# A change to a kernel

A Trainium2 kernel in raw Bass. Each change is traced through the code before it is run; then its result is given, and at the end why.

## The inputs

From the reference program:

~~~python
D_MODEL = 1024
BATCH = 1
SEQ = 1024
DEPTH = 1
DEC_BATCH = 8
DEC_SEQ = 1
PAST_LEN = 8192
PAGE_SIZE = 128
LRU_W = D_MODEL
LRU_HEADS = 16
LRU_BLOCK = LRU_W // LRU_HEADS
LRU_C = 8.0
CONV_W = 4
SSD_INNER = D_MODEL
SSD_HEADS = 16
SSD_HEAD_DIM = SSD_INNER // SSD_HEADS
SSD_GROUPS = 2
SSD_STATE = 128
SSD_CHUNK = 128
SSD_CONV_DIM = SSD_INNER + 2 * SSD_GROUPS * SSD_STATE
MIX_W = LRU_W + SSD_INNER
IN_COLS = 2 * LRU_W + SSD_INNER + SSD_CONV_DIM + SSD_HEADS
SPLITS = (LRU_W, 2 * LRU_W, 2 * LRU_W + SSD_INNER, 2 * LRU_W + SSD_INNER + SSD_CONV_DIM)
N_EXPERT_GROUPS = 4
EXPERTS_PER_GROUP = 8
N_EXPERTS = N_EXPERT_GROUPS * EXPERTS_PER_GROUP
TOP_K = 2
D_FF_EXPERT = D_MODEL // 2
MOE_BLOCK = 128
N_MOD = 6
LN_EPS = 1e-5
RMS_EPS = 1e-6
kernel_name = 'hymba_rglru_ssd_hmoe_step'
~~~

The reference program's inputs, by name, type and shape:

~~~text
x_prompt: float32 [1, 1024, 1024]
x_sample: float32 [8, 1, 1024]
c_prompt: float32 [1, 1024]
c_sample: float32 [8, 1024]
state_lru_conv: float32 [1, 8, 3, 1024]
state_lru_h: float32 [1, 8, 1024]
state_ssd_conv: float32 [1, 8, 3, 1536]
state_ssd: float32 [1, 8, 16, 64, 128]
w_ada: float32 [1, 1024, 6144]
b_ada: float32 [1, 6144]
w_in: float32 [1, 1024, 4624]
lru_conv_w: float32 [1, 4, 1024]
lru_conv_b: float32 [1, 1024]
lru_wa: float32 [1, 16, 64, 64]
lru_ba: float32 [1, 16, 64]
lru_wx: float32 [1, 16, 64, 64]
lru_bx: float32 [1, 16, 64]
lru_lambda: float32 [1, 1024]
lru_norm_g: float32 [1, 1024]
ssd_conv_w: float32 [1, 4, 1536]
ssd_conv_b: float32 [1, 1536]
ssd_dt_bias: float32 [1, 16]
ssd_a_log: float32 [1, 16]
ssd_d: float32 [1, 16]
ssd_norm_g: float32 [1, 1024]
w_out: float32 [1, 2048, 1024]
ln1_g: float32 [1, 1024]
ln1_b: float32 [1, 1024]
w_rg: float32 [1, 1024, 4]
b_rg: float32 [1, 4]
w_re: float32 [1, 1024, 32]
b_re: float32 [1, 32]
w_gate: float32 [1, 32, 1024, 512]
w_up: float32 [1, 32, 1024, 512]
w_down: float32 [1, 32, 512, 1024]
ln2_g: float32 [1, 1024]
ln2_b: float32 [1, 1024]
~~~

## The kernel

This version passes the check below. Parts that the changes do not touch are left out, as marked.

~~~python
from contextlib import ExitStack
import numpy as np
import concourse.bass as bass
from concourse import mybir
F32 = mybir.dt.float32
F32R = mybir.dt.float32r
I32 = mybir.dt.int32
U32 = mybir.dt.uint32
ALU = mybir.AluOpType
ACT = mybir.ActivationFunctionType
AX = mybir.AxisListType
P = 128
D = 1024
KT = D // P
SEQ = 1024
NT = SEQ // P
DEC = 8
CONV = 4
HEADS = 16
HD = 64
STATE = 128
XBC = D + 4 * STATE
XT = XBC // P
COL_G, COL_Z, COL_XBC = D, 2 * D, 3 * D
COL_DT = COL_XBC + XBC
# ... lines 26 to 32 left out
TE = SEQ + DEC * CONV
CH = TE // 3
S0 = SEQ + CONV - 1
# ... lines 36 to 38 left out
LRU_C = 8.0
class Chain:
    def __init__(self, eng, sem, base=0):
        self.eng, self.sem, self.base, self.n = eng, sem, base, 0
# ... lines 43 to 46 left out
def build_step(nc, x_prompt, x_sample, c_prompt, c_sample, state_lru_conv, state_lru_h, state_ssd_conv,
               state_ssd, w_ada, b_ada, w_in, lru_conv_w, lru_conv_b, lru_wa, lru_ba, lru_wx, lru_bx,
# ... lines 49 to 57 left out
    with ctx:
# ... lines 59 to 62 left out
        x_d = dram("x_d", [KT, P, TE])
        z_d = dram("z_d", [KT, P, TE])
        y_d = dram("y_d", [2 * KT, P, SEQ])
        acs_d = dram("acs_d", [NT, HEADS * P])
        bcs_d = dram("bcs_d", [4, DEC * P])
        xp1_d = dram("xp1_d", [SEQ + DEC, D])
        v_d = dram("v_d", [SEQ + DEC, D])
        f_d = dram("f_d", [2 * (SEQ + DEC), D])
        ident = sb("ident", [P, P])
# ... lines 72 to 86 left out
        PS = ctx.enter_context(nc.psum_tensor("PS", [P, 8, 512], F32))
# ... lines 88 to 90 left out
        def at(off, *dims, parts=P, base=None):
            n = int(np.prod(dims))
            a = base
            if base is None:
                a, off = (arena, off) if off < SPLIT else (upper, off - SPLIT)
            assert off + n <= a.shape[1], (off, dims)
            v = a[0:parts, off:off + n]
            if len(dims) == 2:
                v = v.rearrange("p (a b) -> p a b", a=dims[0])
            if len(dims) == 3:
                v = v.rearrange("p (a b c) -> p a b c", a=dims[0], b=dims[1])
            return v
# ... lines 103 to 106 left out
        ssT = sb("ssT", [P, 2, KT, 9], scope=first)
        spl = sb("spl", [P, KT, 2], scope=first)
# ... lines 109 to 113 left out
        bada4 = sb("bada4", [P, 3, 512], scope=first)
        lnst = sb("lnst", [P, 2, 16], scope=first)
        sm = sb("sm", [P, 8, 24], scope=first)
        upper_scope = ExitStack()
        upper = sb("upper", [P, WORDS - SPLIT], scope=upper_scope)
        uT = at(0, KT, TE)
# ... lines 120 to 134 stand in the diff
        xo = [at(21064 + TE * b, TE) for b in range(2)]
        xlc, gl, thr, thi, la, lt, yl = [at(TE * i, TE) for i in range(7)]
        la2 = yl
        xst = at(7 * TE, KT, P)
        SEG, ER = [at(A0 + 2048 * i, HEADS, P) for i in range(2)]
        zst, ysC, xw, xdt = [at(18816 + 1024 * i, KT, P) for i in range(4)]
        S = [at(12672 + 1024 * i, KT, P) for i in range(2)]
# ... lines 142 to 144 left out
        xbl = bada4[:, :, :].rearrange("p a n -> p (a n)")[:, 0:1060]
        wraw = [at(40832 + 2048 * b + 1024, KT, P) for b in range(2)]
        dcT = at(A0 + 12032, 2 * DEC, parts=HEADS)
        bcr = at(A0 + 12160, 4 * P, parts=DEC)
        co = at(A0 + 12672, (KT + XT) * P, parts=27)
        ho = at(A0 + 15232, D, parts=9)
        So = at(A0 + 16256, KT, P)
        acsT = at(47000, P)
        EX = at(45184, KT, P, parts=HEADS)
        itmp = at(46240, NBLK).bitcast(I32)
        dtT = [at(o, 512, parts=HEADS) for o in (23176, 47128)]
        tokid = at(46208, NTT).bitcast(I32)
        upper_scope.close()
        us = sb("us", [P, 2, KT, TE], F32R, scope=first)
# ... lines 159 to 161 left out
        def sem(name):
            s = nc.alloc_semaphore(name)
            in_first.append(s)
            return s
        pool_gate = sem("pool_gate")
        vector_gate = sem("vector_gate")
        c_loaded = sem("c_loaded")
        rows_loaded = sem("rows_loaded")
# ... lines 170 to 178 stand in the diff
        c_zeroed = sem("c_zeroed")
        xt_loaded = [sem(f"xt_loaded{t}") for t in range(NT + 1)]
# ... lines 181 to 185 left out
        xnT_mm = sem("xnT_mm")
        xnT_ready = sem("xnT_ready")
        u_ready = sem("u_ready")
# ... lines 189 to 194 left out
        uh_ready = sem("uh_ready")
        ul_ready = sem("ul_ready")
# ... lines 197 to 239 left out
        ls_ready = sem("ls_ready")
        yl_ready = sem("yl_ready")
# ... lines 242 to 253 stand in the diff
        gpsimd_once = sem("gpsimd_once")
        (IDENT_MADE, TRI_MADE, EX_MADE, _, UZ, XB2_ZEROED, XB_ZEROED, BD_ZEROED) = \
            (1, 2, 3, 6, 7, 9, 11, 13)
        win_t = w_in[0].rearrange("(k p) n -> p k n", p=P)
        wada_t = w_ada[0].rearrange("(k p) n -> p k n", p=P)
        with nc.Block() as block:
            @block.sync
            def _(sp):
                sp.dma_start(cin[0:1, :], c_prompt).then_inc(c_loaded, 16)
                sp.dma_start(cin[1:9, :], c_sample).then_inc(c_loaded, 16)
                def load_w(col, b):
                    sp.dma_start(wsl[b], win_t[:, :, bass.ds(col, P)]).then_inc(w_loaded[b], 16)
                def load_late(n):
# ... lines 267 to 277 stand in the diff
                    sp.dma_start(Dh[:, :], ssd_d.rearrange("a h -> h a")).then_inc(small_loaded, 16)
                sp.dma_start(dtb[:, 0, :], ssd_dt_bias[0:1, :].to_broadcast([P, HEADS])).then_inc(small_loaded, 16)
                sp.dma_start(dtb[:, 1, :], ssd_a_log[0:1, :].to_broadcast([P, HEADS])).then_inc(small_loaded, 16)
                sp.dma_start(wdt[:, :, :], win_t[:, :, COL_DT:COL_DT + HEADS]).then_inc(small_loaded, 16)
                for t in range(KT):
                    sp.wait_ge(wl_ready[t % 2], t // 2 + 1)
                    load_w(COL_XBC + (t + 2) * P, t % 2)
# ... lines 285 to 288 left out
                for b in range(2):
                    sp.wait_ge(wl_ready[b], 5)
                    load_w(COL_XBC + (10 + b) * P, b)
                for r in (1, 2):
                    sp.wait_ge(mod_ready, r)
                    for g in range(4):
                        chunk = 4 * r + g
                        sp.dma_start(mod_d[:, chunk * 512:(chunk + 1) * 512], modS[r][32 * g:32 * g + 9, :])\
                            .then_inc(mod_stored, 16)
                with sp.Fori(0, 4) as i:
                    for b in range(2):
                        sp.wait_ge(wl_ready[b], i + 6)
                        load_w(i * (2 * P) + (COL_Z + b * P), b)
                for j in range(NT):
# ... lines 303 to 309 left out
                    sp.dma_start(SEG, acs_d[j:j + 1, :].to_broadcast([P, HEADS * P])
# ... lines 311 to 328 left out
                sp.dma_start(prompt_ssd_conv[0, 0], co[0:3, D:D + XBC]).then_inc(out_stored, 16)
                sp.dma_start(sample_ssd_conv[0].rearrange("b k n -> (b k) n"), co[3:27, D:D + XBC])\
# ... lines 331 to 339 left out
            def _(gp):
                step = Chain(gp, gc)
                step(gp.memset(ident[:, :], 0.0))
                gp.affine_select(out=ident[:, :], in_=ident[:, :], compare_op=ALU.not_equal, fill=1.0, base=0,
# ... lines 344 to 349 stand in the diff
                step(gp.memset(EX, 1.0))
                step(gp.affine_select(out=EX, in_=EX, compare_op=ALU.is_ge, fill=0.0, base=0,
# ... lines 352 to 359 left out
                step(gp.affine_select(out=tokv[:, :], in_=tokv[:, :], compare_op=ALU.is_ge, fill=0.0,
                                      base=SEQ + DEC - 1, pattern=[[-P, NTT]], channel_multiplier=-1))
                step(gp.tensor_copy(tokS[:, 0, :], tokv[:, :]))
                step(gp.tensor_scalar(tokS[:, 1, :], tokv[:, :], float(SEQ + DEC), None, ALU.add))
                step(gp.affine_select(out=tokS[:, 1, :], in_=tokS[:, 1, :], compare_op=ALU.is_ge, fill=0.0,
                                      base=SEQ + DEC - 1, pattern=[[-P, NTT]], channel_multiplier=-1))
                gp.tensor_scalar(desc[:, :], itmp[:, 0:EG], -1.0, float(EG), ALU.mult, ALU.add).then_inc(gpsimd_once, 1)
                gp.tensor_copy(eidx[:, :], itmp[:, 0:NE]).then_inc(gpsimd_once, 1)
# ... lines 368 to 374 stand in the diff
                    for b in range(2):
                        gp.wait_ge(xo_ready[b], i + 1)
# ... lines 377 to 394 left out
                for j in range(NT):
# ... lines 396 to 399 left out
                    gp.dma_start(y_d[j], yl[:, 0:SEQ]).then_inc(yl_stored, 16)
# ... lines 401 to 405 left out
            def copy3(b):
                return PS[:, b:b + 3, 0:CH]
# ... lines 408 to 413 stand in the diff
                                 (prow[7:8, :], lru_lambda), (prow[8:9, :], lru_norm_g),
                                 (prow[9:10, :], ssd_norm_g), (prow[10:18, :], state_lru_h[0]),
                                 (prow[18:42, :], state_lru_conv[0].rearrange("b k n -> (b k) n"))):
                    act.dma_start(dst, src).then_inc(rows_loaded, 16)
                for dst, src in ((prow2[0:4, :], ssd_conv_w[0]), (prow2[4:5, :], ssd_conv_b),
                                 (prow2[5:29, :], state_ssd_conv[0].rearrange("b k n -> (b k) n"))):
# ... lines 420 to 434 stand in the diff
                                   PS[:, 2 * (t % 2):2 * (t % 2) + 2, :].rearrange("p a (k t) -> p (a k) t", t=P),
                                   ACT.Copy).then_inc(xnT_ready, 1)
                act.wait_ge(c_zeroed, 2)
                for t in range(NT + 1):
                    rows = P if t < NT else DEC
                    act.wait_ge(var_ready, t + 1)
                    act.activation(lnst[0:rows, t % 2, 14:15], lnst[0:rows, t % 2, 13:14], ACT.Sqrt,
                                   bias=eps[0:rows, :]).then_inc(std_ready, 1)
# ... lines 443 to 448 stand in the diff
                    act.wait_ge(conv_done[b], r)
                    act.activation(xb2[b][:, 3:3 + TE].rearrange("p (a t) -> p a t", a=3), copy3(3 * b),
                                   ACT.Copy).then_inc(px_copied[b], 1)
                    act.wait_ge(px_copied[b], r + 1)
                    rows = xb2[b][:, SEQ + 3:SEQ + 3 + 4 * DEC].rearrange("p (r k) -> p r k", k=4)
# ... lines 454 to 457 left out
                    act.activation(cso[:, bass.ds(t + KT, 1), 0:3].rearrange("p a k -> p (a k)"),
                                   xb2[b][:, SEQ:SEQ + 3], ACT.Copy).then_inc(al, 1)
# ... lines 460 to 464 left out
                    act.activation(cth[b], cacc[b], ACT.Tanh).then_inc(cth_ready[b], 1)
                def w_high(b, r, raw=None):
# ... lines 467 to 477 stand in the diff
                def z_tile(b, i):
                    act.wait_ge(proj_mm[b], i + 7)
                    act.wait_ge(xo_ready[b], i + 6)
                    act.activation(cth[b].rearrange("p (a t) -> p a t", a=3), copy3(3 * b), ACT.Tanh,
                                   scale=0.5).then_inc(cth_ready[b], 1)
                with act.Fori(0, 6) as i:
                    for b in range(2):
                        w_high(b, i + 1)
                        conv_tile(b, i, i * 2 + b)
                act.wait_ge(tensor_once, DTP_MM)
# ... lines 488 to 490 left out
                w_high(0, 7)
                z_tile(0, 0)
                act.wait_ge(vector_once, DTE_IN)
                act.activation(dtr[:, 6, :, :], dtr[:, 7, :, :], ACT.Exp, scale=-1.0).then_inc(scalar_once, 1)
                act.activation(dtb[:, 1, :], dtb[:, 1, :], ACT.Exp).then_inc(scalar_once, 1)
                w_high(1, 7)
                z_tile(1, 0)
                with act.Fori(1, 3) as i:
                    for b in range(2):
                        w_high(b, i + 7)
                        z_tile(b, i)
                act.wait_ge(vector_once, DXE_IN)
                act.activation(DXW[:, 0:NT, :], DXW[:, 0:NT, :], ACT.Exp).then_inc(scalar_once, 1)
                act.activation(CD[:, 0:NT, :], TOT[:, 0:NT, :], ACT.Exp).then_inc(scalar_once, 1)
                act.activation(CD[:, NT, :], DTA[:, NT, :], ACT.Exp).then_inc(scalar_once, 1)
                for b in range(2):
                    z_tile(b, 3)
                    w_high(b, 10, wraw[b])
                for j in range(NT):
# ... lines 510 to 512 left out
                    act.activation(ER, SEG, ACT.Exp).then_inc(er_ready, 1)
# ... lines 514 to 522 left out
                    act.activation(xbl[:, 3:3 + TE].rearrange("p (a t) -> p a t", a=3), copy3(0),
                                   ACT.Copy).then_inc(xl_copied, 1)
                    act.wait_ge(xl_copied, j + 1)
                    rows = xbl[:, SEQ + 3:SEQ + 3 + 4 * DEC].rearrange("p (r k) -> p r k", k=4)
# ... lines 527 to 529 left out
                    act.activation(cso[:, j, 0:3], xbl[:, SEQ:SEQ + 3], ACT.Copy).then_inc(al, 1)
# ... lines 531 to 533 left out
                    act.activation(SEG, SEG, ACT.Exp).then_inc(segx_ready, 1)
                    if j + 1 < NT:
                        w_high(0, 11 + j, wraw[0])
# ... lines 537 to 542 left out
                    act.activation(thr.rearrange("p (a t) -> p a t", a=3), copy3(0), ACT.Tanh, scale=0.5,
                                   bias=PT1[:, j, 5:6]).then_inc(thr_ready, 1)
                    act.wait_ge(thr_ready, j + 1)
                    act.activation(lt, thr, ACT.Tanh, scale=spl[:, j, 0:1], bias=spl[:, j, 0:1]).then_inc(lt_ready, 1)
                    act.activation(la, thr, ACT.Exp, scale=spl[:, j, 1:2], bias=spl[:, j, 1:2]).then_inc(la_ready, 1)
# ... lines 548 to 553 left out
                    act.activation(thi.rearrange("p (a t) -> p a t", a=3), copy3(3), ACT.Tanh, scale=0.5,
                                   bias=PT1[:, j, 6:7]).then_inc(thi_ready, 1)
                    if j + 1 < NT:
                        w_high(1, 11 + j, wraw[1])
                    act.wait_ge(ls_ready, j * 2 + 1)
                    act.activation(lt, lt, ACT.Sqrt, scale=0.25).then_inc(ls_ready, 1)
                act.wait_ge(tensor_once, CO_MM)
                for a in range(5):
                    step(act.activation(co[:, 512 * a:512 * a + 512], PS[0:27, a, :], ACT.Copy))
                act.wait_ge(tensor_once, HO_MM)
                act.activation(ho.rearrange("p (a n) -> p a n", a=2), PS[0:9, 5:7, :], ACT.Copy).then_inc(scalar_once, 1)
                act.sem_inc(scalar_once, 1)
                act.wait_ge(tensor_once, SO_MM)
                act.activation(So, PS[:, 0:2, :].rearrange("p a (k n) -> p (a k) n", n=P), ACT.Copy).then_inc(scalar_once, 1)
            @block.tensor
            def _(pe):
                pe.wait_ge(gpsimd_once, IDENT_MADE)
                pe.wait_ge(rows_loaded, 16 * 9)
                for k in range(KT):
                    mm = pe.transpose(PS[:, 4, 42 * k:42 * k + 42], prow[:, k * P:(k + 1) * P], ident[0:42, 0:42])
                mm.then_inc(tensor_once, 1)
                pe.wait_ge(rows2_loaded, 16 * 3)
                for k in range(XT):
                    mm = pe.transpose(PS[:, 5, 29 * k:29 * k + 29], prow2[:, k * P:(k + 1) * P], ident[0:29, 0:29])
                mm.then_inc(tensor_once, 1)
                pe.wait_ge(vector_once, CS_READY)
                for k in range(KT):
                    mm = pe.transpose(PS[:, 6, 9 * k:9 * k + 9], cs[:, k * P:(k + 1) * P], ident[0:9, 0:9])
                mm.then_inc(tensor_once, 1)
                pe.wait_ge(vector_once, CT_READY)
                def ada(bank, k, w):
                    for g in range(4):
                        mm = pe.matmul(PS[32 * g:32 * g + 32, bank, :], cT[:, k, :], w[:, 512 * g:512 * g + 512],
                                       start=(k == 0), stop=(k == KT - 1))
                    return mm
                def x_turn(t):
                    pe.wait_ge(xn_ready, t + 1)
                    pe.wait_ge(xnT_ready, t - 1) if t > 1 else None
                    for k in range(KT):
# ... lines 593 to 626 stand in the diff
                    pe.wait_ge(wl_ready[b], w_round + 1)
# ... lines 628 to 633 stand in the diff
                        for i, j in PARTS:
                            for a in range(3):
                                mm = pe.matmul(PS[:, 3 * b + a, 0:CH], wss[b][:, i, k, :], us[:, j, k, a * CH:(a + 1) * CH],
# ... lines 637 to 639 left out
                for t in range(KT):
                    if t > 1:
# ... lines 642 to 648 stand in the diff
                with pe.Fori(4, 6) as i:
                    for b in range(2):
# ... lines 651 to 669 left out
                for t in range(NT):
                    pe.transpose(PS[:, 6, 128 + HEADS * t:128 + HEADS * (t + 1)], dtT[t // 4][:, P * (t % 4):P * (t % 4) + P],
                                 ident[0:HEADS, 0:HEADS])
                for k in range(KT):
                    mm = pe.matmul(PS[0:DEC, 6, 128 + HEADS * NT:128 + HEADS * NTT], uT[:, k, S0:TE:CONV], wdt[:, k, :],
# ... lines 675 to 682 left out
                pe.wait_ge(vector_once, DTA_READY)
# ... lines 684 to 687 left out
                pe.transpose(PS[:, 7, 2 * P:3 * P], ACS[:, 0:NT, :].rearrange("p c h -> p (c h)"), ident[:, :])\
# ... lines 689 to 692 left out
                def chunk_products(j):
# ... lines 694 to 698 left out
                    for g in range(2):
                        mm = pe.transpose(PS[:, 7, P * g:P * g + P], BC[:, g, part], ident[:, :])
                    mm.then_inc(cb_mm, 1)
                pe.wait_ge(xo_ready[0], 10)
                for j in range(NT):
# ... lines 704 to 709 left out
                    for k in range(KT):
                        mm = pe.transpose(PS[:, 6 + k // 4, P * (k % 4):P * (k % 4) + P], xst[:, k, :], ident[:, :])
# ... lines 712 to 744 left out
                pe.transpose(PS[0:HEADS, 7, 0:DEC], DT[0:DEC, NT, :], ident[0:DEC, 0:DEC])
                pe.transpose(PS[0:HEADS, 7, DEC:2 * DEC], CD[0:DEC, NT, :], ident[0:DEC, 0:DEC]).then_inc(tensor_once, 1)
                for i in range(4):
                    mm = pe.transpose(PS[0:DEC, 6, P * i:P * (i + 1)], BC[:, i, S0:TE:CONV], ident[:, :])
                mm.then_inc(tensor_once, 1)
                pe.wait_ge(al, 2 * (NT + XT))
                for k in range(KT + XT):
                    mm = pe.transpose(PS[0:27, k // 4, P * (k % 4):P * (k % 4) + P], cso[:, k, :], ident[:, :])
# ... lines 753 to 759 left out
                for k in range(KT):
                    mm = pe.transpose(PS[0:9, 5 + k // 4, P * (k % 4):P * (k % 4) + P], hso[:, k, :], ident[:, :])
                mm.then_inc(tensor_once, 1)
                pe.wait_ge(scalar_once, CO_READY)
                for k in range(KT):
                    mm = pe.transpose(PS[:, k // 4, P * (k % 4):P * (k % 4) + P], S[0][:, k, :], ident[:, :])
                mm.then_inc(tensor_once, 1)
            @block.vector
            def _(ve):
                step = Chain(ve, vc)
                def log1p_exp_minus(out, x, z, s, s2, q):
                    step(ve.tensor_scalar(s, z, 2.0, None, ALU.add))
                    step(ve.reciprocal(s, s))
                    step(ve.tensor_tensor(s, s, z, ALU.mult))
                    step(ve.tensor_tensor(s2, s, s, ALU.mult))
                    step(ve.tensor_scalar(q, s2, 1.0 / 15, None, ALU.mult))
                    for c in (13, 11, 9, 7, 5, 3):
                        step(ve.scalar_tensor_tensor(out=q, in0=q, scalar=1.0 / c, in1=s2, op0=ALU.add, op1=ALU.mult))
                    step(ve.scalar_tensor_tensor(out=q, in0=q, scalar=1.0, in1=s, op0=ALU.add, op1=ALU.mult))
                    step(ve.tensor_scalar(out, x, 0.0, None, ALU.max))
                    step(ve.scalar_tensor_tensor(out=out, in0=q, scalar=2.0, in1=out, op0=ALU.mult, op1=ALU.add))
# ... lines 781 to 783 left out
                ve.wait_ge(tensor_once, PT1_MM)
                step(ve.tensor_copy(PT1[:, :, :], PS[:, 4, 0:42 * KT].rearrange("p (k c) -> p k c", k=KT)))
                ve.wait_ge(tensor_once, PT2_MM)
# ... lines 787 to 789 left out
                ve.wait_ge(tensor_once, CT_MM)
                ve.wait_ge(c_zeroed, 2)
                ve.tensor_scalar(cT[:, :, 0:9], PS[:, 6, 0:72].rearrange("p (k c) -> p k c", k=KT), 0.5, None, ALU.mult)\
                    .then_inc(vector_once, 1)
# ... lines 794 to 803 stand in the diff
                    for h in range(2):
                        ve.bn_stats(lnst[q, d, 6 * h:6 * h + 6], xt[t][:, 512 * h:512 * h + 512]).then_inc(lnst_ready, 1)
                    ve.wait_ge(lnst_ready, 2 * t + 2)
                    ve.bn_aggr(lnst[q, d, 12:14], lnst[q, d, 0:12].rearrange("p (a s) -> p a s", a=2)).then_inc(var_ready, 1)
                def x_norm(t, rows):
# ... lines 809 to 812 left out
                    ve.tensor_scalar(xt[t], xt[t], lnst[q, d, 12:13], lnst[q, d, 15:16], ALU.subtract, ALU.mult)\
# ... lines 814 to 820 left out
                x_norm(NT, DEC)
                def w_low(b, r, raw=None):
# ... lines 823 to 859 stand in the diff
                        st(ve.scalar_tensor_tensor(out=out, in0=row[:, k:k + TE], scalar=cur[:, k:k + 1], in1=out,
                                                   op0=ALU.mult, op1=ALU.add))
                    ve.scalar_tensor_tensor(out=out, in0=row[:, 3:3 + TE], scalar=cur[:, 3:4], in1=out,
# ... lines 863 to 882 left out
                def mod_out(r):
                    ve.wait_ge(late_mm, KT * r)
                    ve.tensor_tensor(modS[r], PS[:, 5 + r, :], bada4[:, r, :], ALU.add).then_inc(mod_ready, 1)
                for r in (1, 2):
                    with ve.Fori(2 * r - 2, 2 * r) as i:
                        for b in range(2):
                            w_low(b, i + 1)
# ... lines 890 to 892 left out
                with ve.Fori(0, 2) as i:
                    for b in range(2):
                        w_low(b, i + 5)
                        conv_tile(b, i + 4, i * 2 + (8 + b),
                                  BC[:, bass.ds(i * 2 + b, 1), :].rearrange("p a t -> p (a t)"))
                w_low(0, 7)
                z_tile(0, 0)
                ve.wait_ge(tensor_once, DT_MM)
                raw, az, s1, s2, q1 = dtr[:, 2, :, :], dtr[:, 7, :, :], dtr[:, 3, :, :], dtr[:, 4, :, :], dtr[:, 5, :, :]
                step(ve.memset(raw, 0.0))
                step(ve.tensor_tensor(raw[:, 0:NT, :], PS[:, 6, 128:256].rearrange("p (t h) -> p t h", h=HEADS),
                                      dtb[:, 0:1, :].to_broadcast([P, NT, HEADS]), ALU.add))
# ... lines 905 to 908 left out
                log1p_exp_minus(DT, raw, dtr[:, 6, :, :], s1, s2, q1)
                ve.scalar_tensor_tensor(out=DTA, in0=DT, scalar=-1.0, in1=dtb[:, 1:2, :].to_broadcast([P, NT + 1, HEADS]),
                                        op0=ALU.mult, op1=ALU.mult).then_inc(vector_once, 1)
                w_low(1, 7)
                z_tile(1, 0)
                with ve.Fori(1, 3) as i:
                    for b in range(2):
                        w_low(b, i + 7)
                        z_tile(b, i)
                ve.wait_ge(tensor_once, ACS_MM)
# ... lines 919 to 924 left out
                ve.wait_ge(tensor_once, ACST_MM)
                ve.tensor_copy(acsT, PS[:, 7, 2 * P:3 * P]).then_inc(vector_once, 1)
                ve.wait_ge(tensor_once, DCH_MM)
# ... lines 928 to 930 left out
                for b in range(2):
                    z_tile(b, 3)
                    w_low(b, 10, wraw[b])
# ... lines 934 to 939 left out
                for j in range(NT):
# ... lines 941 to 945 left out
                    ve.tensor_tensor(CBm, PS[:, 6, 0:2 * P].rearrange("p (g l) -> p g l", g=2),
                                     tri[:, :].unsqueeze(1).to_broadcast([P, 2, P]), ALU.mult).then_inc(cbm_ready, 1)
# ... lines 948 to 955 left out
                    st(ve.tensor_tensor(heads(xdt), xps, per_head(DT, j).to_broadcast([P, HEADS, HD]), ALU.mult))
                    ve.tensor_tensor(heads(xw), xps, per_head(DXW, j).to_broadcast([P, HEADS, HD]), ALU.mult)\
# ... lines 958 to 960 left out
                    for g in range(2):
                        ve.tensor_tensor(SEG[:, 8 * g:8 * g + 8, :], SEG[:, 8 * g:8 * g + 8, :],
                                         CBm[:, g:g + 1, :].to_broadcast([P, 8, P]), ALU.mult).then_inc(m_ready, 1)
                    for g in range(2):
                        ve.tensor_tensor(ER[:, 8 * g:8 * g + 8, :], ER[:, 8 * g:8 * g + 8, :],
                                         BC[:, 2 + g:3 + g, j * P:(j + 1) * P].to_broadcast([P, 8, P]),
# ... lines 967 to 1006 left out
                    ve.tensor_copy(yS[:, j, :], yl[:, S0:TE:CONV]).then_inc(ys_copied, 1)
# ... lines 1008 to 1010 left out
                ve.wait_ge(tensor_once, DC_MM)
                ve.tensor_copy(dcT, PS[0:HEADS, 7, 0:2 * DEC]).then_inc(vector_once, 1)
                ve.wait_ge(tensor_once, BCR_MM)
                ve.tensor_copy(bcr, PS[0:DEC, 6, :]).then_inc(vector_once, 1)
                ve.wait_ge(tensor_once, EX_MM)
# ... lines 1016 to 1081 left out
        def sem(name):
            return ctx.enter_context(nc.semaphore("late_" + name))
# ... lines 1084 to 1095 left out
        uh_ready = sem("uh_ready")
        ul_ready = sem("ul_ready")
# ... lines 1098 to 1161 left out
        vector_once = sem("vector_once")
# ... lines 1163 to 1169 left out
        with nc.Block() as block:
            @block.sync
            def _(sp):
# ... lines 1173 to 1181 left out
                for dst, src in ((gate1, mod_d[0:1, 2 * D:3 * D]), (ln1g, ln1_g), (ln1b, ln1_b),
                                 (sc2, mod_d[0:1, 4 * D:5 * D]), (sh2, mod_d[0:1, 3 * D:4 * D])):
                    sp.dma_start(dst, src.to_broadcast([P, D])).then_inc(rows1_loaded, 16)
                for b in range(2):
                    sp.dma_start(xr[b], x_prompt[0, b * P:(b + 1) * P, :]).then_inc(xr_loaded[b], 16)
                for dst, src in ((wr[:, :, 0:NG], w_rg[0]), (wr[:, :, NG:NG + NE], w_re[0])):
                    sp.dma_start(dst, src.rearrange("(k p) n -> p k n", p=P)).then_inc(wr_loaded, 16)
                sp.dma_start(brb[:, 0:NG], b_rg.to_broadcast([P, NG])).then_inc(wr_loaded, 16)
                sp.dma_start(brb[:, NG:NG + NE], b_re.to_broadcast([P, NE])).then_inc(wr_loaded, 16)
# ... lines 1191 to 1198 left out
                with sp.Fori(0, 3) as i:
                    for b in range(2):
# ... lines 1201 to 1204 left out
                        sp.dma_start(xr[b], x_prompt[0, bass.ds((i * 2 + (2 + b)) * P, P), :]).then_inc(xr_loaded[b], 16)
                        store(i * 2 + b, b, P)
                sp.wait_ge(xr_used, 7)
                sp.dma_start(xr[0][0:DEC, :], x_sample[:, 0, :]).then_inc(xr_loaded[2], 16)
# ... lines 1209 to 1238 left out
                for dst, src in ((gate2, mod_d[0:1, 5 * D:6 * D]), (ln2g, ln2_g), (ln2b, ln2_b)):
                    sp.dma_start(dst, src.to_broadcast([P, D])).then_inc(rows2n_loaded, 16)
# ... lines 1241 to 1256 left out
                sp.dma_start(xf[NT][0:DEC, :], xp1_d[SEQ:SEQ + DEC, :]).then_inc(xf_loaded[NT], 16)
# ... lines 1258 to 1269 left out
            def _(gp):
# ... lines 1271 to 1277 left out
                for i, src in enumerate((x_d, z_d)):
                    gp.dma_start(xzs[:, i, :, :], src[:, :, SEQ:TE].rearrange("k p t -> p k t")).then_inc(xzs_loaded, 16)
# ... lines 1280 to 1317 left out
                gp.tensor_tensor(inblk, inblk, tokS[:, :, :].rearrange("p a t -> p (a t)").unsqueeze(2)
                                 .to_broadcast([P, 2 * NTT, NBLK]), ALU.mult).then_inc(gpsimd_once, 1)
# ... lines 1320 to 1357 left out
            def _(act):
                for k in range(KT):
                    act.wait_ge(wo_loaded[k // 4], 16)
                    act.activation(WO[0][:, k, :], WO[0][:, k, :], ACT.Copy, scale=PT1[:, k, 8:9]).then_inc(wog_ready[0], 1)
# ... lines 1362 to 1394 left out
                act.activation(gon[:, 3, :, 0:NG], gon[:, 3, :, 0:NG], ACT.Exp).then_inc(scalar_once, 1)
                act.activation(gsm[:, 4, :], gsm[:, 4, :], ACT.Exp).then_inc(scalar_once, 1)
# ... lines 1397 to 1421 left out
                def half_tanh(e):
                    act.wait_ge(gate_mm, e + 1)
                    act.wait_ge(h_ready, e)
                    act.activation(hth, PS[:, 2, :], ACT.Tanh, scale=0.5).then_inc(hth_ready, 1)
# ... lines 1426 to 1473 left out
            def _(pe):
# ... lines 1475 to 1541 left out
                def x_turn(e):
                    pe.wait_ge(xg_loaded, e * 16 + 16)
                    pe.wait_ge(xh_ready, e)
                    pe.wait_ge(xl_ready, e)
                    for c in range(KT):
                        mm = pe.transpose(PS[:, c // 4, P * (c % 4):P * (c % 4) + P], xg[:, c::KT], ident[:, :])
                    mm.then_inc(eT_mm, 1)
# ... lines 1549 to 1619 left out
            def _(ve):
# ... lines 1621 to 1705 left out
                for a, oh in enumerate((o1, o2h)):
                    ve.tensor_tensor(gtmp[a].rearrange("p t (g e) -> p t g e", g=NG),
                                     ohg.unsqueeze(3).to_broadcast([P, NTT, NG, EG]),
                                     oh.unsqueeze(2).to_broadcast([P, NTT, NG, EG]), ALU.mult).then_inc(vector_once, 1)
# ... lines 1710 to 1757 left out
                ve.tensor_tensor(inrow, rowidx.unsqueeze(1).to_broadcast([P, 2 * NTT, P]),
                                 nblk.unsqueeze(2).to_broadcast([P, 2 * NTT, P]), ALU.is_equal).then_inc(vector_once, 1)
# ... lines 1760 to 1903 left out
~~~

## The check

Each version is built for the chip and then run in the instruction-level simulator with its race detector on. The run must end, and the outputs must be finite and agree with the reference within bounds. A version can fail by a data race, a semaphore race, a deadlock, NaN or inf, wrong values, a read of memory that it has not written, or a refusal by the build. The simulator fills memory that was never written with NaN and refuses most reads of bytes that still belong to an earlier tile. The race detector takes semaphore waits and drains, with what follows from them, as order. Queue order serves between TensorE's matmuls and transposes, except in the row-tile case below; on another engine it does not order a compute instruction's write after an earlier compute instruction's read, whatever the distance. It also counts as data races, when nothing orders them, two engines on one PSUM bank and 32-partition quadrant, reads included; two matmuls from different row tiles of one tiling mode into one bank and quadrant; and two Pool instructions in which different Q7 cores both read or both write the same 16 partitions, the cores being counted from each operand's start partition. A wait on an engine's compute instruction covers its earlier compute instructions. Most reads of SBUF or PSUM bytes last written under another tensor's name are refused, padding included.

## Change 1, to the kernel above

~~~diff
--- before.py
+++ after.py
@@ -120,15 +120,16 @@
         BC = at(8448, 4, TE)
         wsl = [at(12672 + 1024 * b, KT, P) for b in range(2)]
         A0 = 14720
-        slab = [at(23936 + 2048 * k, 2048) for k in range(KT)]
+        pair = [[at(23936 + 8448 * s + 2112 * c, KT, 256) for s in range(2)] for c in range(4)]
         late = [at(8448 + 2048 * b, 2048) for b in range(2)]
         xt = [at(A0 + 1024 * t, D) for t in range(NT)]
         xt.append(at(22912, D, parts=DEC))
         cin, cs = [at(1024 * i, D, parts=9) for i in range(2)]
-        prow = at(2048, D, parts=42)
-        prow2 = at(3072, XBC, parts=29)
+        prow = at(8448, D, parts=42)
+        prow2 = at(9472, XBC, parts=29)
         cT = at(47128, KT, 32)
-        modS = [at(o, 512) for o in (A0, 46300, 23176)]
+        modS = [None] + [at(o, 512) for o in (46300, 23176)]
+        modP, badaP = at(46300, 4, P), at(43904, 4, P)
         xb2 = [at(A0 + 1060 * b, 1060) for b in range(2)]
         cacc = [at(16840 + TE * b, TE) for b in range(2)]
         cth = [at(18952 + TE * b, TE) for b in range(2)]
@@ -170,9 +171,14 @@
         rows2_loaded = sem("rows2_loaded")
         small_loaded = sem("small_loaded")
         bada_loaded = sem("bada_loaded")
-        slab_loaded = [sem(f"slab_loaded{k}") for k in range(KT)]
+        pair_loaded = [sem(f"pair_loaded{c}") for c in range(4)]
         late_loaded = [sem(f"late_loaded{b}") for b in range(2)]
         ada_mm = sem("ada_mm")
+        ss_mm = sem("ss_mm")
+        ss_ready = sem("ss_ready")
+        bada_ready = sem("bada_ready")
+        sample_ready = sem("sample_ready")
+        mod0_ready = sem("mod0_ready")
         late_mm = sem("late_mm")
         mod_ready = sem("mod_ready")
         mod_stored = sem("mod_stored")
@@ -242,12 +248,12 @@
         yl_stored = sem("yl_stored")
         ysc_stored = sem("ysc_stored")
         tensor_once = sem("tensor_once")
-        (PT1_MM, PT2_MM, CT_MM, SS_MM, DTP_MM, DCH_MM, DT_MM, ACS_MM, ACST_MM, DC_MM, BCR_MM,
-         CO_MM, EX_MM, HO_MM, SO_MM) = range(1, 16)
+        (PT1_MM, PT2_MM, CT_MM, DTP_MM, DCH_MM, DT_MM, ACS_MM, ACST_MM, DC_MM, BCR_MM,
+         CO_MM, EX_MM, HO_MM, SO_MM) = range(1, 15)
         vector_once = sem("vector_once")
-        (CS_READY, PT_READY, CT_READY, LAM_READY, MOD0_READY, SS_READY, SAMPLE_READY, DTE_IN, DTA_READY,
+        (CS_READY, PT_READY, CT_READY, LAM_READY, DTE_IN, DTA_READY,
          ACS_COPIED, DXE_IN, ACST_READY, DC_READY, BCR_READY, _) = \
-            (1, 3, 4, 5, 6, 7, 8, 9, 10, 12, 13, 14, 15, 16, 17)
+            (1, 3, 4, 5, 6, 7, 9, 10, 11, 12, 13, 14)
         scalar_once = sem("scalar_once")
         (CSIG_READY, LAMEXP, DTT_READY, DT_EXP, DXE_READY, HO_READY, CO_READY, SO_READY) = \
             (1, 2, 4, 6, 9, 10, 11, 12)
@@ -267,11 +273,19 @@
                     k, chunk = n % KT, 4 * (1 + n // KT)
                     sp.dma_start(late[n % 2], wada_t[:, k, chunk * 512:(chunk + 4) * 512])\
                         .then_inc(late_loaded[n % 2], 16)
-                for k in range(KT):
-                    sp.dma_start(slab[k], wada_t[:, k, 0:2048]).then_inc(slab_loaded[k], 16)
-                    if k == 5:
-                        for b in range(2):
-                            load_w(COL_XBC + b * P, b)
+                for t in range(0, NT, 2):
+                    sp.dma_start(xt[t], x_prompt[0, t * P:(t + 1) * P, :]).then_inc(xt_loaded[t], 16)
+                def load_pair(c):
+                    for s in range(2):
+                        sp.dma_start(pair[c][s], wada_t[:, :, s * D + 256 * c:s * D + 256 * (c + 1)])\
+                            .then_inc(pair_loaded[c], 16)
+                load_pair(0)
+                load_w(COL_XBC, 0)
+                load_pair(1)
+                load_pair(2)
+                load_w(COL_XBC + P, 1)
+                load_pair(3)
+                sp.wait_ge(tensor_once, PT2_MM)
                 for n in range(2):
                     load_late(n)
                 with nc.allow_non_contiguous_dma(reason="one value per head"):
@@ -344,6 +358,15 @@
                                  pattern=[[-1, P]], channel_multiplier=1).then_inc(gpsimd_once, 1)
                 gp.memset(eps[:, :], LN_EPS).then_inc(c_zeroed, 1)
                 gp.memset(cT, 0.0).then_inc(c_zeroed, 1)
+                for g in range(4):
+                    gp.dma_start(bada4[32 * g:32 * g + 32, :, :],
+                                 b_ada.rearrange("a (r g n) -> g a r n", r=3, g=4)[g].to_broadcast([32, 3, 512]))\
+                        .then_inc(bada_loaded, 16)
+                for g in range(4):
+                    gp.dma_start(badaP[32 * g:32 * g + 32, :, :],
+                                 b_ada[:, 0:2 * D].rearrange("a (s c i n) -> s i a c n", s=2, c=4, i=2)[g // 2, g % 2]
+                                 .to_broadcast([32, 4, P])).then_inc(bada_loaded, 16)
+                gp.dma_start(xt[NT], x_sample[:, 0, :]).then_inc(xt_loaded[NT], 16)
                 step(gp.memset(ones[:, :], 1.0))
                 gp.affine_select(out=tri[:, :], in_=ones[:, :], compare_op=ALU.is_ge, fill=0.0, base=0,
                                  pattern=[[1, P]], channel_multiplier=-1).then_inc(gpsimd_once, 1)
@@ -368,7 +391,7 @@
                 gp.tensor_copy(qidx[:, :], itmp[:, :]).then_inc(gpsimd_once, 1)
                 gp.wait_ge(vector_once, CT_READY)
                 gp.memset(uT[:, :, SEQ:TE], 0.0).then_inc(gpsimd_once, 1)
-                gp.wait_ge(tensor_once, SS_MM)
+                gp.wait_ge(xnT_mm, NT)
                 for b in range(2):
                     gp.memset(xb2[b][:, 0:3], 0.0).then_inc(gpsimd_once, 1)
                 with gp.Fori(0, 4) as i:
@@ -408,6 +431,8 @@
             @block.scalar
             def _(act):
                 step = Chain(act, ac)
+                for t in range(1, NT, 2):
+                    act.dma_start(xt[t], x_prompt[0, t * P:(t + 1) * P, :]).then_inc(xt_loaded[t], 16)
                 for dst, src in ((prow[0:4, :], lru_conv_w[0]), (prow[4:5, :], lru_conv_b),
                                  (prow[5:6, :], lru_ba.rearrange("a h i -> a (h i)")),
                                  (prow[6:7, :], lru_bx.rearrange("a h i -> a (h i)")),
@@ -420,15 +445,6 @@
                     act.dma_start(dst, src).then_inc(rows2_loaded, 16)
                 act.wait_ge(c_loaded, 32)
                 act.activation(cs, cin, ACT.Tanh, scale=0.5).then_inc(scalar_once, 1)
-                for t in range(NT):
-                    act.dma_start(xt[t], x_prompt[0, t * P:(t + 1) * P, :]).then_inc(xt_loaded[t], 16)
-                act.dma_start(xt[NT], x_sample[:, 0, :]).then_inc(xt_loaded[NT], 16)
-                for g in range(4):
-                    act.dma_start(bada4[32 * g:32 * g + 32, :, :],
-                                  b_ada.rearrange("a (r g n) -> g a r n", r=3, g=4)[g].to_broadcast([32, 3, 512]))\
-                        .then_inc(bada_loaded, 16)
-                act.wait_ge(vector_once, LAM_READY)
-                act.activation(sm[:, 1, 0:8], sm[:, 0, 0:8], ACT.Exp, scale=-1.0).then_inc(scalar_once, 1)
                 def xnT_out(t):
                     act.wait_ge(xnT_mm, t + 1)
                     act.activation(uT[:, :, t * P:(t + 1) * P],
@@ -443,6 +459,8 @@
                     if t > 1:
                         xnT_out(t - 2)
                 xnT_out(NT - 1)
+                act.wait_ge(vector_once, LAM_READY)
+                act.activation(sm[:, 1, 0:8], sm[:, 0, 0:8], ACT.Exp, scale=-1.0).then_inc(scalar_once, 1)
                 def conv_tile(b, r, t):
                     act.wait_ge(proj_mm[b], r + 1)
                     act.wait_ge(gpsimd_once, XB2_ZEROED)
@@ -467,11 +485,12 @@
                     act.wait_ge(w_loaded[b], r * 16 + 16)
                     act.wait_ge(proj_mm[b], r)
                     act.activation(wss[b][:, 0, :, :], wsl[b] if raw is None else raw, ACT.Copy).then_inc(wh_ready[b], 1)
-                for b in range(2):
-                    w_high(b, 0)
+                w_high(0, 0)
                 for k in range(KT):
+                    if k == 5:
+                        w_high(1, 0)
                     act.wait_ge(u_ready, k + 1)
-                    act.wait_ge(vector_once, SAMPLE_READY)
+                    act.wait_ge(sample_ready, k // 2 + 1)
                     act.activation(us[:, 0, k, :], uT[:, k, :], ACT.Copy).then_inc(uh_ready, 1)
                 act.wait_ge(small_loaded, 64)
                 act.activation(wdts[:, 0, :, :], wdt[:, :, :], ACT.Copy).then_inc(uh_ready, 1)
@@ -593,34 +612,31 @@
                         mm = pe.transpose(PS[:, 2 * (t % 2) + k // 4, P * (k % 4):P * (k % 4) + P],
                                           xt[t][:, k * P:(k + 1) * P], ident[:, :])
                     mm.then_inc(xnT_mm, 1)
-                def ada_first(k):
-                    pe.wait_ge(slab_loaded[k], 16)
-                    mm = ada(7, k, slab[k])
-                    if k == KT - 1:
-                        mm.then_inc(ada_mm, 1)
-                x_turn(0)
-                x_turn(1)
-                ada_first(0)
-                x_turn(2)
-                x_turn(3)
-                ada_first(1)
-                x_turn(4)
-                x_turn(5)
-                ada_first(2)
-                x_turn(6)
-                ada_first(3)
-                x_turn(7)
+                def ada_pair(c):
+                    pe.wait_ge(pair_loaded[c], 32)
+                    if c > 1:
+                        pe.wait_ge(mod0_ready, c - 1)
+                    for k in range(KT):
+                        for g in range(4):
+                            mm = pe.matmul(PS[32 * g:32 * g + 32, 6 + c % 2, 0:P], cT[:, k, :],
+                                           pair[c][g // 2][:, k, P * (g % 2):P * (g % 2) + P],
+                                           start=(k == 0), stop=(k == KT - 1))
+                    mm.then_inc(ada_mm, 1)
+                    pe.wait_ge(mod0_ready, c + 1)
+                    if c > 1:
+                        pe.wait_ge(ss_ready, c - 1)
+                    pe.transpose(PS[:, 4 + c % 2, 0:P], modP[:, c, :], ident[:, :]).then_inc(ss_mm, 1)
+                for t in range(NT):
+                    x_turn(t)
                 pe.wait_ge(xn_ready, NT + 1)
+                pe.wait_ge(xnT_ready, NT - 1)
+                for k in range(KT):
+                    mm = pe.transpose(PS[:, 0, 8 * k:8 * k + 8],
+                                      xt[NT][:, k * P:(k + 1) * P], ident[0:DEC, 0:DEC])
+                mm.then_inc(xnT_mm, 1)
                 pe.wait_ge(vector_once, PT_READY)
-                for k in range(KT):
-                    mm = pe.transpose(PS[:, 5, 8 * k:8 * k + 8], xt[NT][:, k * P:(k + 1) * P], ident[0:DEC, 0:DEC])
-                mm.then_inc(xnT_mm, 1)
-                for k in range(4, KT):
-                    ada_first(k)
-                pe.wait_ge(vector_once, MOD0_READY)
-                for c in range(4):
-                    mm = pe.transpose(PS[:, 6, P * c:P * (c + 1)], modS[0][:, P * c:P * (c + 1)], ident[:, :])
-                mm.then_inc(tensor_once, 1)
+                ada_pair(0)
+                ada_pair(1)
                 PARTS = ((0, 0), (0, 1), (1, 0))
                 def project_split(b, w_round, by_slice=False, half_way=None):
                     pe.wait_ge(wh_ready[b], w_round + 1)
@@ -628,6 +644,8 @@
                     for k in range(KT):
                         if half_way is not None and k == KT // 2:
                             chunk_products(half_way)
+                        if by_slice and k in (2, 4):
+                            ada_pair(k // 2 + 1)
                         if by_slice:
                             pe.wait_ge(uh_ready, k + 1)
                             pe.wait_ge(ul_ready, k + 1)
@@ -642,7 +660,7 @@
                         pe.wait_ge(px_copied[t % 2], t // 2)
                     project_split(t % 2, t // 2, by_slice=(t == 0))
                     if t == 0:
-                        pe.wait_ge(vector_once, SS_READY)
+                        pe.wait_ge(mod0_ready, 4)
                     for n in (2 * t, 2 * t + 1):
                         pe.wait_ge(late_loaded[n % 2], 16 * (n // 2) + 16)
                         ada(6 + n // KT, n % KT, late[n % 2]).then_inc(late_mm, 1)
@@ -794,10 +812,11 @@
                 lamv = [sm[:, i, 0:8] for i in range(6)]
                 step(ve.tensor_scalar(lamv[2], PT1[:, :, 7], -1.0, None, ALU.mult))
                 ve.tensor_tensor(lamv[0], lamv[2], PT1[:, :, 7], ALU.max).then_inc(vector_once, 1)
-                ve.wait_ge(scalar_once, LAMEXP)
-                log1p_exp_minus(lamv[0], lamv[2], lamv[1], lamv[3], lamv[4], lamv[5])
-                step(ve.tensor_scalar(spl[:, :, 0], lamv[0], LRU_C / 2, None, ALU.mult))
-                step(ve.tensor_scalar(spl[:, :, 1], lamv[0], -LRU_C / 2, None, ALU.mult))
+                def lam_rates():
+                    ve.wait_ge(scalar_once, LAMEXP)
+                    log1p_exp_minus(lamv[0], lamv[2], lamv[1], lamv[3], lamv[4], lamv[5])
+                    step(ve.tensor_scalar(spl[:, :, 0], lamv[0], LRU_C / 2, None, ALU.mult))
+                    step(ve.tensor_scalar(spl[:, :, 1], lamv[0], -LRU_C / 2, None, ALU.mult))
                 def x_stats(t, rows):
                     q, d = slice(0, rows), t % 2
                     ve.wait_ge(xt_loaded[t], 16)
@@ -823,37 +842,46 @@
                     ve.wait_ge(wh_ready[b], r + 1)
                     ve.tensor_tensor(wss[b][:, 1, :, :], wsl[b] if raw is None else raw, wss[b][:, 0, :, :],
                                      ALU.subtract).then_inc(wl_ready[b], 1)
-                ve.wait_ge(bada_loaded, 64)
-                step(ve.tensor_scalar(bada4[64:128, 0, :], bada4[64:128, 0, :], 1.0, None, ALU.add))
+                ve.wait_ge(bada_loaded, 128)
+                step(ve.tensor_scalar(badaP[64:128, :, :], badaP[64:128, :, :], 1.0, None, ALU.add))
                 step(ve.tensor_scalar(bada4[0:64, 2, :], bada4[0:64, 2, :], 1.0, None, ALU.add))
-                for b in range(2):
-                    w_low(b, 0)
-                ve.wait_ge(ada_mm, 1)
+                ve.wait_ge(xnT_ready, NT)
                 ve.wait_ge(xnT_mm, NT + 1)
-                ve.tensor_tensor(modS[0], PS[:, 7, :], bada4[:, 0, :], ALU.add).then_inc(vector_once, 1)
-                ve.wait_ge(tensor_once, SS_MM)
-                ve.tensor_copy(ssT[:, :, :, :].rearrange("p s (h c) n -> p c (s h) n", c=4),
-                               PS[:, 6, :].rearrange("p (c g n) -> p c g n", c=4, g=4)[:, :, :, 0:9])\
-                    .then_inc(vector_once, 1)
                 ve.wait_ge(gpsimd_once, UZ)
-                ve.wait_ge(vector_once, SS_READY)
-                step(ve.tensor_tensor(uT[:, :, S0:TE:CONV], PS[:, 5, 0:64].rearrange("p (k t) -> p k t", k=KT),
-                                      ssT[:, 1, :, 1:9], ALU.mult))
-                ve.tensor_tensor(uT[:, :, S0:TE:CONV], uT[:, :, S0:TE:CONV], ssT[:, 0, :, 1:9], ALU.add)\
-                    .then_inc(vector_once, 1)
-                ve.wait_ge(xnT_ready, NT)
-                def u_slice(k):
-                    ve.tensor_scalar(uT[:, k, 0:SEQ], uT[:, k, 0:SEQ], ssT[:, 1, k, 0:1], ssT[:, 0, k, 0:1],
-                                     ALU.mult, ALU.add).then_inc(u_ready, 1)
+                step(ve.tensor_copy(uT[:, :, S0:TE:CONV], PS[:, 0, 0:64].rearrange("p (k t) -> p k t", k=KT)))
+                def u_pair(c):
+                    ve.wait_ge(ada_mm, c + 1)
+                    ve.tensor_tensor(modP[:, c, :], PS[:, 6 + c % 2, 0:P], badaP[:, c, :], ALU.add).then_inc(mod0_ready, 1)
+                    ve.wait_ge(ss_mm, c + 1)
+                    ve.tensor_copy(ssT[:, :, 2 * c:2 * c + 2, :],
+                                   PS[:, 4 + c % 2, 0:P].rearrange("p (s i n) -> p s i n", s=2, i=2)[:, :, :, 0:9])\
+                        .then_inc(ss_ready, 1)
+                    ve.wait_ge(ss_ready, c + 1)
+                    rows = uT[:, 2 * c:2 * c + 2, S0:TE:CONV]
+                    for k in (2 * c, 2 * c + 1):
+                        ve.tensor_scalar(uT[:, k, 0:SEQ], uT[:, k, 0:SEQ], ssT[:, 1, k, 0:1], ssT[:, 0, k, 0:1],
+                                         ALU.mult, ALU.add).then_inc(u_ready, 1)
+                        if k == 2 * c:
+                            step(ve.tensor_tensor(rows, rows, ssT[:, 1, 2 * c:2 * c + 2, 1:9], ALU.mult))
+                            ve.tensor_tensor(rows, rows, ssT[:, 0, 2 * c:2 * c + 2, 1:9], ALU.add).then_inc(sample_ready, 1)
                 def u_low(k):
                     ve.wait_ge(uh_ready, k + 1)
                     ve.tensor_tensor(us[:, 1, k, :], uT[:, k, :], us[:, 0, k, :], ALU.subtract).then_inc(ul_ready, 1)
-                u_slice(0)
-                u_slice(1)
-                for k in range(KT):
-                    u_low(k)
-                    if k + 2 < KT:
-                        u_slice(k + 2)
+                u_pair(0)
+                w_low(0, 0)
+                u_low(0)
+                u_low(1)
+                u_pair(1)
+                u_low(2)
+                u_low(3)
+                lam_rates()
+                u_pair(2)
+                u_low(4)
+                u_low(5)
+                u_pair(3)
+                w_low(1, 0)
+                u_low(6)
+                u_low(7)
                 def conv(out, row, cur, st, done):
                     st(ve.tensor_scalar(out, row[:, 0:TE], cur[:, 0:1], cur[:, 4:5], ALU.mult, ALU.add))
                     for k in (1, 2):
~~~

### Trace

1. The diff, in order.
- Layout: `slab` becomes `pair[c][s]` at 23936+8448s+2112c, 2048 words each. `prow`/`prow2` move to 8448/9472. `modS[0]` is dropped, `modP` is at 46300 and `badaP` at 43904.
- Semaphores: `pair_loaded`, `ss_mm`, `ss_ready`, `bada_ready`, `sample_ready` and `mod0_ready` are new. The `tensor_once` and `vector_once` constants are renumbered.
- SP: even `xt` loads, pair loads, and a wait on `PT2_MM` before `load_late`.
- Pool: `bada4`, `badaP` and `xt[NT]` DMAs. The `xb2` memset waits on `xnT_mm`.
- Scalar: odd `xt` loads come first, the lambda Exp moves later, and `w_high(1, 0)` moves inside the k loop.
- TensorE: `ada_pair` uses banks 6/7 and 4/5, and the sample transposes use bank 0.
- Vector: `lam_rates` is delayed, and `u_pair` interleaves with `u_low` and `w_low`.

2. Counters. `tensor_once` has 14 names against `range(1, 15)`; the removed SS_MM was the fourth. `vector_once` has 12 names and 12 values. Three increments (MOD0, SS, SAMPLE) are gone, so DTE_IN falls from 9 to 6, DTA from 10 to 7, and BCR from 16 to 13. `scalar_once` still counts cs Tanh, then the lambda Exp as 2. `bada_loaded` collects 4+4 DMAs, 128, as waited. Each `pair_loaded[c]` gets 32. Counts agree.

3. Does `prow` at 8448 (to 9472) or `prow2` (to 11008) meet another user? `late` covers 8448 to 12544. SP has `sp.wait_ge(tensor_once, PT2_MM)` before `load_late(0)`, and TensorE increments that after both transpose sets. BC is written later still. The move matters because `uT` (0 to 8448) is now written sooner. `cin`/`cs` still lie in `uT`, but the `xnT_mm` increments follow the `cs` transposes on TensorE, and scalar waits on them before writing. The pool memset waits CT_READY. Ordered.

4. `pair` against `us`. The last pair ends at 38720+2048 = 40768. `us` is 2·8·1056 = 16896 words; if it starts at 23936, as the layout suggests, it ends at 40832. Then `us[:, s, 2c:2c+2, :]` starts at 23936+8448s+2112c, exactly `pair[c][s]`. Scalar writes `us[:, 0, k, :]` after `u_ready` k+1 and `sample_ready` k//2+1. Both follow `ve.wait_ge(ada_mm, c + 1)`, so pair c's matmuls have finished reading. Vector's `u_low` waits on `uh_ready`, which follows that. For k=7, c=3 the chain is the same. Each slice is rewritten under the name `us` before TensorE reads it.

5. `badaP` occupies 43904 to 44416, where `wraw[1]` starts; `wss[1]`'s low half probably lies there too, though its declaration is left out. Can `w_low(1, 0)` overwrite it under a pending read? The last read is in `u_pair(3)`, with an increment of `mod0_ready` to 4. TensorE waits for 4 before its fourth transpose, and vector waits `ss_mm` 4 before going on to `w_low(1, 0)`. That round trip orders the write. `w_high(1, 0)` writes only the high half, below 43904.

6. `modP` at 46300 to 46812 is what `modS[1]` held. `mod_out(1)` comes after all four `ss_mm` waits, so the transposes have read it.

7. Contents. Quadrant g holds s=g//2, i=g%2. The matmul takes columns s·1024+256c+128i. `badaP` rearranges `(s c i n)` and picks [s, i], the same column. The transpose gives free index 32g+n, read as `(s i n)` and cut to 0:9, into `ssT[:, s, 2c+i, n]`. The +1 on partitions 64 to 127 is s=1, the scale. Rows 9 to 31 of `cT` are zero by the memset, which vector waited for. All is finite and correctly placed.

8. PSUM. The sample transposes into bank 0 follow `xnT_ready` 7, so turn 6 is evacuated. Vector copies bank 0 after `xnT_mm` 9 and `xnT_ready` 8, before `u_pair(0)`. Bank 6 was read before CT_READY; banks 4 and 5 before PT_READY. For c=2, bank 6 waits `mod0_ready` 1 and bank 4 `ss_ready` 1; for c=3, 2 and 2. `project_split(0)` on banks 0 to 2 follows `mod0_ready` 2, which covers vector's bank 0 read and its wait on turn 7. `project_split(1)` on banks 3 to 5 waits for `wl_ready[1]`, after vector's last reads of 4 and 5. Late ada in 6/7 waits `mod0_ready` 4. The Trainium skill states that `first_mm` clears the bits of one bank on the quadrants written, so `ada_pair(2)`, inside the projection's open groups in banks 0 to 2, cannot clear theirs.

9. Is there a cycle? TensorE at k=2 waits `mod0_ready` 3. Vector reaches it through `u_pair(1)`, `u_low(2)`, `u_low(3)` and `lam_rates`. Those need `ss_mm` 2 (already issued), `uh_ready` 4 from scalar, and LAMEXP, which scalar issues before `w_high(0, 0)`. At k=4 TensorE waits `mod0_ready` 4. Vector needs `u_low(5)`, hence scalar's k=5, hence `w_high(1, 0)`, hence `w_loaded[1]`, a DMA SP issues before its PT2 wait. `proj_mm[1]` is waited at 0. k=6 and 7 follow `u_pair(3)`, whose `ada_mm` 4 precedes TensorE's wait. No cycle.

10. Vector's own hazards. The Trainium skill warns that a same-engine read after write needs a semaphore. `ssT` is read after `wait ss_ready`. The sample copy and the `rows` multiply pass through `step`, whose body is left out but is the kernel's chaining helper. `u_low` reads `uT` after `uh_ready`, which scalar raised after `u_ready` and `sample_ready`. UZ precedes the sample copy.

11. `xb2` memset touches 14720 and 15780, inside `xt[0]` and `xt[1]`. `xnT_mm` 8 means all eight prompt transposes have finished, and vector's writes precede them through `xn_ready`. The `xt` loads now start first on three queues, with nothing printed using that region before them. `x_sample` fits eight rows.

12. Delayed `lam_rates`: scalar reads `sm[:, 0]` and writes `sm[:, 1]` after LAM_READY, and vector waits LAMEXP before overwriting. `spl` is consumed much later. New operands are fp32 with at most one PSUM input, and no pool compute instruction reads PSUM.

13. Forecast: no fault stands. The riskiest access is `badaP` under `w_low(1, 0)`, closed by `ve.wait_ge(ss_mm, c + 1)` after TensorE's `mod0_ready` wait. The residual doubt lies in the omitted declarations. A pass is expected.

Verdict before the run: it passes the check (chance of passing: 84 in 100).

### Result

The version passed the check.

## Why change 1 passed

A near version failed with a data race:

~~~text
RaceCondition: Single-core race (core 0)
WRITE(us) without proper synchronization with prior op WRITE(upper) that updates pair_loaded2 to 16, but this WRITE only waited on pair_loaded2 >= 0. The prior op is SDMA packets on HWDGE queue of SP (qSPDynamicHW) engines 0,1,2,3,4,5,6,7,8,9,10,11,12,13,14,15 (#11 on engine 0).
Prior Instruction I-63 :  SP DMACopy out=[dt.float32@upper_set+8192:[[23704, 128], [256, 8], [1, 256]]] in=[dt.float32@in_w_ada_dram_set+512:[[6144, 128], [786432, 8], [1, 256]]] queue=qSPDynamicHW mode=Copy oob_is_err=True cce_op=AluOpType.bypass single_packet=False ant_dge_precooked=True  update:S[pair_loaded2]+=16
[cut]
~~~

From that version to this one:

~~~diff
--- before.py
+++ after.py
@@ -121,5 +121,5 @@
         wsl = [at(12672 + 1024 * b, KT, P) for b in range(2)]
         A0 = 14720
-        pair = [[at(23936 + 4096 * c + 2048 * s, KT, 256) for s in range(2)] for c in range(4)]
+        pair = [[at(23936 + 8448 * s + 2112 * c, KT, 256) for s in range(2)] for c in range(4)]
         late = [at(8448 + 2048 * b, 2048) for b in range(2)]
         xt = [at(A0 + 1024 * t, D) for t in range(NT)]
~~~

The new order writes `us` while later `pair` slabs are still loading or unread. That is safe only if each `us` slice lands on a slab already consumed.

With `23936 + 8448 * s + 2112 * c`, `pair[c][s]` starts where `us[:, s, 2c]` does: one half of `us` is 8·1056 = 8448 words, two slices are 2112, and a slab is 2048. `u_low(2c)` and `u_low(2c+1)` therefore overwrite only `pair[c][1]`, and scalar's copies only `pair[c][0]`. Both come after `ve.wait_ge(ada_mm, c + 1)`, behind which stand `pe.wait_ge(pair_loaded[c], 32)` and pair c's matmuls.

The near version differs in that one line. Its `4096 * c + 2048 * s` put `pair[2][0]` at words 8192 to 10240. The message names that DMA: `upper_set+8192`, source offset 512, `pair_loaded2` to 16. `us[:, 1, 0, :]` covers 8448 to 9504. The message does not name the writing instruction. It is likely `u_low(0)`, which runs after `ada_mm` 1 only and so has waited on `pair_loaded2 >= 0`. `us[:, 0, 7, :]` also overlaps that slab, but follows `u_ready` 8 and thus all four pairs.

The deciding rule, that a compute instruction's overwrite of bytes an earlier DMA writes must be synchronized with that DMA's completion, here by a semaphore chain, is in the message; the Trainium skill's DMA page also makes the full completion increment the evidence that data has landed.

On a chip. No chip run of this version is shown, and a pass in the simulator leaves that open.

The trace in hindsight. Step 4 decided it: it recounts the slab and slice addresses and ties each overwrite to `ada_mm`. Its assumption "if it starts at 23936, as the layout suggests" is supported by the near version's message, where `pair[2][0]` is 8192 words into `upper`.

Step 11 is false in "now start first on three queues": on SP, `sp.dma_start(cin[0:1, :], c_prompt)` and the `cin[1:9, :]` load come before the `xt` loads, and on Pool the eight bias DMAs come before the load of `xt[NT]`. Nothing depended on it.

Step 3's "The move matters because" is not borne out as a matter of order. In both versions TensorE issues the `prow` and `prow2` transposes before every `x_turn`, and the writes of `uT` wait on `xnT_mm` or `CT_READY`, so the old addresses would also have been read before `uT` was written.

Step 5 guesses where `wss[1]` lies, step 10 rests on the left-out body of `step`, and step 13 concedes omitted declarations. The pass shows no fault there in the simulator. Step 13 names `badaP` as riskiest; the near run shows the slab layout of step 4 to be the sharper risk.

To carry over. When a buffer is overwritten slice by slice while parts of an older overlaid one are still loading, compute both address ranges per slice, and check that the wait before each overwrite reaches the load and last read of every old slab it touches.
